# A change to a kernel

A Trainium2 kernel in raw Bass. Each change is traced through the code before it is run; then its result is given, and at the end why.

## The inputs

From the reference program:

~~~python
D_MODEL = 1024
BATCH = 1
SEQ = 256
DEPTH = 1
CHUNK = 64
N_META = 16
Q_BLOCK = 128
EPS = 1e-6
GLA_HEADS = 4
GLA_DK = 64
GLA_DV = 128
GLA_GATE_RANK = 16
GLA_TAU = 16.0
GLA_QK = GLA_HEADS * GLA_DK
GLA_VW = GLA_HEADS * GLA_DV
MLA_HEADS = 4
MLA_Q_RANK = 256
MLA_KV_RANK = 128
MLA_NOPE = 128
MLA_ROPE = 64
MLA_V = 128
MLA_OUT = MLA_HEADS * MLA_V
ROPE_BASE = 10000.0
D_MIX = GLA_VW + MLA_OUT
IN_WIDTHS = (GLA_QK, GLA_QK, GLA_VW, GLA_VW, GLA_GATE_RANK, MLA_Q_RANK, MLA_KV_RANK, MLA_ROPE)
D_IN = sum(IN_WIDTHS)
N_GROUPS = 8
EXPERTS_PER_GROUP = 8
N_EXPERTS = N_GROUPS * EXPERTS_PER_GROUP
TOP_K = 2
D_EXPERT = 512
MOE_BLOCK = 128
DEPTH_2 = 2
N_MEM = 256
N_MIXERS = 2
D_MIX_2 = D_MODEL
XA_HEADS = 4
XA_HEAD_DIM = D_MODEL // 16
D_XA = XA_HEADS * XA_HEAD_DIM
D_TOK = D_MIX_2 - D_XA
CONV_WIDTH = 3
ML_HEADS = 4
ML_HEAD_DIM = D_TOK // ML_HEADS
ML_CHUNK = 64
QK_CONV_WIDTH = 4
D_FF = 256 * int(math.ceil(8 * D_MODEL / 3 / 256))
LN_EPS = 1e-5
def setup_inputs(seed=0):
    out = dict(first_inputs(seed))
    for name, value in second_inputs(seed + 1).items():
        if name != "x":
            out[name + "_2"] = value
    return out
def setup_inputs(seed=0):
    import zlib
    import numpy as np
    out = dict(_drawn_inputs(seed))
    spreads = {}
    factors = {'gla_out_norm': 17.936,
     'mla_q_norm': 5.203,
     'mla_kv_norm': 6.314,
     'router_group_b': 33.719,
     'router_expert_b': 21.985,
     'head_norm_g_2': 29.938,
     'gla_b_a': 3.688,
     'ffn_norm': 7.242}
    for name, (base, spread) in spreads.items():
        noise = np.random.default_rng([zlib.crc32(name.encode()), seed]).standard_normal(out[name].shape)
        drawn = base * np.exp(spread * noise) if base else spread * noise
        out[name] = __import__('jax').numpy.asarray(drawn.astype(out[name].dtype))
    for name, factor in factors.items():
        out[name] = (out[name] * factor).astype(out[name].dtype)
    return out
~~~

## The kernel

This version passes the check below. Parts that the changes do not touch are left out, as marked.

~~~python
import numpy as np
from contextlib import ExitStack
import concourse.bass as bass
from concourse import mybir
F32 = mybir.dt.float32
I32 = mybir.dt.int32
ALU = mybir.AluOpType
ACT = mybir.ActivationFunctionType
AX = mybir.AxisListType
P = 128
D = 1024
KD = D // P
S = 256
TT = S // P
# ... lines 15 to 28 left out
NG, EG, NE, DE = 8, 8, 64, 512
# ... lines 30 to 38 left out
SLOTS = 8
XCHUNKS = 3 * NE
XH, XD = 4, 64
NM = 256
# ... lines 43 to 65 left out
def mid(ap, n):
    return ap.unsqueeze(2).broadcast_to([ap.shape[0], ap.shape[1], n])
def rep(ap, n):
    return ap.unsqueeze(1).broadcast_to([ap.shape[0], n, ap.shape[1]])
# ... lines 70 to 94 left out
class Front:
    def __init__(self, K, M, E, Y):
        self.K, self.M, self.E, self.Y, self.nc, self.ps, self.dram = K, M, E, Y, K.nc, K.ps, K.dram
# ... lines 98 to 106 left out
        K, M, Y, ld, dram = self.K, self.M, self.Y, self.ld, self.dram
# ... lines 108 to 158 left out
    def tensor(self, pe):
        K, M, Y, ps, ld = self.K, self.M, self.Y, self.ps, self.ld
# ... lines 161 to 167 left out
        for n in range(WARM):
            pe.matmul(ps[:, 7, 0:P], K.ident[:, :], K.ident[:, :], start=True, stop=True)
        for t in range(TT):
            pe.wait_ge(self.v_u, t + 1)
            for k in range(KD):
                i = pe.transpose(ps[:, 2 * t + k // 4, (k % 4) * P:(k % 4 + 1) * P], K.u[:, t, k * P:(k + 1) * P], K.ident[:, :])
# ... lines 174 to 176 left out
        for k in range(KD):
            i = pe.transpose(ps[:, 4, k * META:(k + 1) * META], M.uM[:, k * P:(k + 1) * P], K.ident[0:META, 0:META])
        i.then_inc(self.turned, 1)
        for n in range(WARM // 2):
            pe.matmul(ps[:, 7, 0:P], K.ident[:, :], K.ident[:, :], start=True, stop=True)
# ... lines 182 to 245 left out
        for t in range(TT):
            for pair in range(2):
                pe.transpose(ps[:, 3, t * S + pair * P:t * S + (pair + 1) * P], M.ke[:, pair, META + t * P:META + (t + 1) * P], K.ident[:, :])
        for pair in range(2):
            i = pe.transpose(ps[:, 0, pair * P:(pair + 1) * P], M.kem[:, pair, :, :].rearrange("p j t -> p (j t)"), K.ident[:, :])
# ... lines 251 to 258 left out
        for t in range(TT):
            pe.wait_ge(self.a_mla, A_MLA["qn"] if t == 0 else A_MLA["vv"])
            for k in range(KD):
                i = pe.transpose(ps[:, 4 + 2 * t + k // 4, (k % 4) * P:(k % 4 + 1) * P], Y.mem[:, t, k * P:(k + 1) * P], K.ident[:, :])
# ... lines 263 to 296 left out
        def keys(half):
            for k in range(4 * half, 4 * half + 4):
                i = pe.matmul(ps[:, 0, NM:2 * NM], Y.wkv0[:, k, 0:P], Y.memT[:, k, :], start=(k == 0), stop=(k == KD - 1))
# ... lines 300 to 315 left out
        for qt in range(TT):
            pe.wait_ge(self.v_mla, V_MLA["p0"] if qt == 0 else V_MLA["p1"])
            for hh in range(MH):
                for kt in range(qt + 1):
                    b = 6 if qt == 0 else 1 + kt
                    pe.transpose(ps[:, b, hh * P:(hh + 1) * P], M.sc[:, qt * MH + hh, META + kt * P:META + (kt + 1) * P], K.ident[:, :])
                i = pe.transpose(ps[0:META, 7 if qt == 0 else 4, hh * P:(hh + 1) * P], M.sc[:, qt * MH + hh, 0:META], K.ident[:, :])
# ... lines 323 to 346 left out
        def turn_rows(t):
            pe.wait_ge(self.v_route, V_ROUTE["h0"] + 2 * t)
            for k in range(KD):
                i = pe.transpose(ps[:, 4 + 2 * t + k // 4, (k % 4) * P:(k % 4 + 1) * P], K.h[:, t, k::KD], K.ident[:, :])
# ... lines 351 to 378 left out
    def late_memory(self, pe, q):
        Y, ps = self.Y, self.ps
        if q == 1:
            pe.wait_ge(self.ld["kv"], 80)
            for x, w in enumerate((Y.wk10, Y.wk11)):
                for k in range(KD):
                    i = pe.matmul(ps[:, 7, x * NM:(x + 1) * NM], w[:, k, :], Y.memT[:, k, :], start=(k == 0), stop=(k == KD - 1))
        elif q == 3:
            for k in range(KD):
                i = pe.matmul(ps[:, 7, 0:NM], Y.wk00[:, k, :], Y.memT[:, k, :], start=(k == 0), stop=(k == KD - 1))
# ... lines 389 to 395 left out
        K, M, ps = self.K, self.M, self.ps
        pe.wait_ge(self.v_route, V_ROUTE["cmp"])
        pe.matmul(ps[0:1, 7, 0:OVER_QUADS * QUAD], K.ones[0:NE, 0:1], M.cmp[:, :], start=True, stop=True).then_inc(self.route, 1)
    def scalar(self, a):
        K, M, Y, ps, ld, dram = self.K, self.M, self.Y, self.ps, self.ld, self.dram
# ... lines 401 to 513 left out
        for par in range(2):
            a.activation(K.memk[0:64, 2 + par, :], ps[64 * par:64 * (par + 1), 0, NM:2 * NM], ACT.Copy)
# ... lines 516 to 521 left out
    def late_memory_out(self, a, q):
        K, ps = self.K, self.ps
        a.wait_ge(self.mem, 5 + q)
        if q == 3:
            for par in range(2):
                i = a.activation(K.memk[0:64, par, :], ps[64 * par:64 * (par + 1), 7, 0:NM], ACT.Copy)
# ... lines 528 to 533 left out
    def vector(self, v):
        K, M, ps, ld = self.K, self.M, self.ps, self.ld
# ... lines 536 to 550 left out
        for t in range(TT):
            for b in range(2):
                v.wait_ge(self.turned, 2 * t + b + 1)
                v.tensor_tensor(M.uT[:, 4 * b:4 * b + 4, META + t * P:META + (t + 1) * P], natural(t, b),
                                mid(M.mixg[:, 4 * b:4 * b + 4], P), ALU.mult).then_inc(self.v_ut, 1)
        v.wait_ge(self.turned, 5)
        v.tensor_tensor(M.uT[:, :, 0:META], ps[:, 4, 0:KD * META].rearrange("p (k n) -> p k n", k=KD),
                        mid(M.mixg[:, :], META), ALU.mult).then_inc(self.v_ut, 1)
# ... lines 559 to 599 left out
        v.tensor_tensor(M.rtc[:, :, :], rq, rep(M.cos[:, META:L], 2), ALU.mult)
        for n in range(4):
            here, there = slice(HR * n, HR * (n + 1)), slice(HR * (n ^ 1), HR * (n ^ 1) + HR)
            i = v.tensor_tensor(M.rtq[here, :, :], rq[there, :, :], rep(M.sin[there, META:L], 2), ALU.mult)
# ... lines 604 to 610 left out
        for n in range(NCH):
            v.wait_ge(self.gla, GLA["u1"] if n < 2 else GLA["u3"])
            if n:
                c(v.tensor_tensor(M.st[:, n, :, :], M.st[:, n - 1, :, :], u(n), ALU.add))
                i = v.tensor_tensor(M.st[:, n, :, :], M.st[:, n, :, :], mid(M.dec[:, :, n], DV), ALU.mult)
            else:
                i = v.tensor_tensor(M.st[:, n, :, :], u(n), mid(M.dec[:, :, n], DV), ALU.mult)
# ... lines 618 to 647 left out
        for t in range(TT):
# ... lines 649 to 652 left out
            for b in range(2):
                i = v.tensor_tensor(M.rT[:, 4 * b:4 * b + 4, t * P:(t + 1) * P],
                                    ps[:, 4 + 2 * t + b, :].rearrange("p (k n) -> p k n", k=4),
                                    mid(M.fng[:, 4 * b:4 * b + 4], P), ALU.mult)
# ... lines 657 to 675 left out
        for t in range(TT):
            c(v.tensor_tensor(M.e64[:, t, :].rearrange("p (g e) -> p g e", g=NG), M.lg[:, t, NG:NG + NE].rearrange("p (g e) -> p g e", g=NG),
                              mid(M.gh[:, t, :], EG), ALU.mult))
# ... lines 679 to 685 left out
        for t in range(TT):
            for dst, one in ((M.x1, M.h1), (M.x2, M.h2)):
                i = v.tensor_tensor(dst[:, t, :].rearrange("p (g e) -> p g e", g=NG), mid(M.gh[:, t, :], EG), rep(one[:, t, :], NG), ALU.mult)
# ... lines 689 to 698 left out
        v.tensor_tensor(M.pos[:, :, :], rank, rep(M.e32[:, :], TT), ALU.add)
# ... lines 700 to 703 left out
        c(v.tensor_tensor(K.slotq[:, :, :], rep(M.first[:, :, :].rearrange("p n t -> p (n t)"), QUADS), mid(K.iotaq[:, :], 2 * TT),
                          ALU.subtract))
    def marked(self, v, pos, slot):
        K, M = self.K, self.M
# ... lines 708 to 715 left out
    def bounds(self, v):
        K, M, ps = self.K, self.M, self.ps
        c = lambda i: K.vc(v, i)
        c(v.tensor_tensor(M.gtm[:, :, :], mid(M.cnt[:, :], RANKS - 1), rep(M.i32[:, 1:RANKS], NE), ALU.is_gt))
# ... lines 720 to 724 left out
        c(v.scalar_tensor_tensor(out=M.e64[:, :, :], in0=M.hot[:, :, :], scalar=1.0 / FAR, in1=rep(M.nb[:, :], TT), op0=ALU.mult, op1=ALU.mult))
# ... lines 726 to 728 left out
        c(v.tensor_tensor(M.e64[0:NE, 0, :], M.ends[0:NE, :], K.ident[0:NE, 0:NE], ALU.mult))
# ... lines 730 to 732 left out
        K, M, ps = self.K, self.M, self.ps
        v.wait_ge(self.route, ROUTE["be"])
        v.tensor_scalar(K.table[:, 0:OVER_QUADS * QUAD], ps[0:1, 7, 0:OVER_QUADS * QUAD], float(NE - 1), None, ALU.min).then_inc(self.v_route, 1)
    def gpsimd(self, g):
        K, M = self.K, self.M
        K.pc(g, g.memset(K.ident[:, :], 0.0))
        g.affine_select(out=K.ident[:, :], in_=K.ident[:, :], compare_op=ALU.not_equal, fill=1.0, base=0, pattern=[[-1, P]],
# ... lines 740 to 754 left out
        K.pc(g, g.affine_select(out=K.earlier[:, :], in_=K.ones[:, :], compare_op=ALU.is_gt, fill=0.0, base=0, pattern=[[1, P]],
                                channel_multiplier=-1))
# ... lines 757 to 776 left out
        g.tensor_tensor(M.rg[:, :, :], M.rg[:, :, :], mid(M.gg[:, :], S), ALU.mult).then_inc(self.masked, 1)
# ... lines 778 to 786 left out
class Experts:
# ... lines 788 to 790 left out
        self.K, self.E, self.N, self.X, self.nc, self.ps = K, E, N, X, K.nc, K.ps
# ... lines 792 to 810 left out
        K, E = self.K, self.E
# ... lines 812 to 846 left out
    def tensor(self, pe):
        K, E, N, ps = self.K, self.E, self.N, self.ps
# ... lines 849 to 854 left out
        def turn_mix():
            for t in range(TT):
                i = pe.transpose(ps[:, 6, t * P:(t + 1) * P], E.mix[:, t, :], K.ident[:, :])
# ... lines 858 to 886 left out
        def combine_half(x, m):
            for t in range(TT):
                pe.matmul(ps[:, 6 - 2 * t + m, :], E.mixT[:, x, t, :], E.y[:, m * 512:(m + 1) * 512], start=True, stop=True)\
                  .then_inc(self.c_mm, 1)
        def turn_hid():
            for f in range(4):
                i = pe.transpose(ps[:, 0, f * P:(f + 1) * P], E.hid[:, f::4], K.ident[:, :])
            return i
        def combine(x, t):
            for c in range(2):
                i = pe.matmul(ps[:, 6 - 2 * t + c, :], E.mixT[:, x, t, :], E.y[:, c * 512:(c + 1) * 512], start=True, stop=True)
# ... lines 898 to 915 left out
        for q in range(QUADS):
# ... lines 917 to 927 left out
            if q == 4:
                pe.wait_ge(self.ld_ln, 80)
                pe.wait_ge(self.front.v_route, V_ROUTE["table"])
                pe.transpose(ps[:, 7, 0:104], N.lnr[:, :], K.ident[0:104, 0:104])
                pe.transpose(ps[:, 7, 104:170], N.cqr[:, :], K.ident[0:66, 0:66]).then_inc(self.ln_mm, 1)
# ... lines 933 to 979 left out
    def scalar(self, a):
        K, E, N, ps, dram = self.K, self.E, self.N, self.ps, self.K.dram
        def mix_copy(x):
            return a.activation(E.mixT[:, x, :, :], ps[:, 6, 0:TT * P].rearrange("p (t n) -> p t n", t=TT), ACT.Copy)
# ... lines 984 to 1028 left out
        K, E, N, ps = self.K, self.E, self.N, self.ps
# ... lines 1030 to 1041 left out
    def vector(self, v):
        K, E, N, ps = self.K, self.E, self.N, self.ps
# ... lines 1044 to 1052 left out
        def gathered(x, b):
            return v.tensor_tensor(E.xT[:, x, 4 * b:4 * b + 4, :], ps[:, 4 + b, :].rearrange("p (k n) -> p k n", k=4),
                                   mid(E.fng[:, 4 * b:4 * b + 4], P), ALU.mult)
# ... lines 1056 to 1145 left out
def whole(K, M, E, N, X, Y, out):
    nc, ps, sem, dram, h = K.nc, K.ps, K.sem, K.dram, K.h
# ... lines 1148 to 1151 left out
    xs = {n: sem("x_" + n) for n in ("qx", "xs_mm", "xmax", "xp", "xt_mm", "xt_out", "share", "xy_mm", "xy_out")}
# ... lines 1153 to 1165 left out
    GQ = 2 * HH + XH * XD
# ... lines 1167 to 1181 left out
    with nc.Block() as block:
# ... lines 1183 to 1220 left out
        def _(pe):
            def fill(bank, count):
                for n in range(count):
                    pe.matmul(ps[:, bank, 0:P], K.ident[:, :], K.ident[:, :], start=True, stop=True)
            def turn(j, t):
                for b in range(2):
                    pe.wait_ge(s["zn"], 4 * j + 2 * t + b + 1)
                    for k in range(4):
                        i = pe.transpose(ps[:, turned_at(j, t) + b, k * P:(k + 1) * P], h[:, t, (4 * b + k) * P:(4 * b + k + 1) * P],
                                         K.ident[:, :])
# ... lines 1231 to 1237 left out
            def ffn(n, j):
                at, t0, t1 = AT_FFN[n], slice(0, P), slice(P, S)
                def product(c, p):
                    bank, lo = GU[p]
                    bank += 4 if c % 2 == 0 else 0
                    for which in range(2):
                        i = at + 2 * c + which
                        w, m = w8(i), N.sums[:, sum_slot(n, 2 * c + which), :, :].rearrange("p j (k f) -> p j k f", k=4)
                        for k in range(4):
                            a, b = {1: (w[:, k, 0:P], N.xT[:, k, t0]), 2: (w[:, 4 + k, 0:P], N.xT[:, 4 + k, t0]),
                                    3: (m[:, 3, k, :], N.xT[:, 4 + k, t1]), 4: (w[:, 4 + k, P:FC], N.xs[:, 3, k, :]),
                                    5: (m[:, 0, k, :], N.xs[:, 0, k, :]), 6: (m[:, 1, k, :], N.xs[:, 1, k, :]),
                                    7: (m[:, 2, k, :], N.xs[:, 2, k, :])}[p]
# ... lines 1251 to 1264 left out
                def mixed(c):
                    pe.wait_ge(s["sum"], FPOS * n + 2 * c + 2)
                    for p in (3, 5, 7, 6, 4):
                        if c == 0 and p == 5:
                            pe.wait_ge(s["tx"], n + 1)
                        product(c, p)
                def down(c, p):
                    i, q = at + 2 * NFC + c, c % 4
                    w, m = w2(i), N.sums[:, sum_slot(n, 2 * NFC + c), :, :]
                    a, b = {1: (N.hT[:, c, 0, :], w[:, 0, 0:512]), 2: (N.hT[:, c, 2, :], w[:, 1, 0:512]),
                            3: (N.hs[:, q, 3, :], w[:, 1, 512:D]), 4: (N.hT[:, c, 3, :], m[:, 3, :]),
                            5: (N.hs[:, q, 0, :], m[:, 0, :]), 6: (N.hs[:, q, 1, :], m[:, 1, :]), 7: (N.hs[:, q, 2, :], m[:, 2, :])}[p]
                    mm = pe.matmul(ps[:, DB[p], :], a, b, start=(c == 0), stop=(c == NFC - 1))
                    if p == 4:
                        mm.then_inc(s["spent"], 1)
                    elif c == NFC - 1:
                        mm.then_inc(s["bank"], 1)
                def wait_down(c):
                    wait_chunk(pe, at + 2 * NFC + c)
                    pe.wait_ge(s["sum"], FPOS * n + 2 * NFC + c + 1)
                    pe.wait_ge(s["hsum"], NFC * n + c + 1)
                if n == 0:
                    fill(2, 6)
                    turn(j, 0)
                    fill(2, 5)
                first_tile(j)
                plain(0)
                turn(j, 1)
                plain(1)
                both_tiles(j)
                mixed(0)
                mixed(1)
                for c in range(2, NFC):
                    plain(c)
                    mixed(c)
                pe.wait_ge(s["post"], NFC * n + NFC - 1)
                for c in range(2):
                    wait_down(c)
                    for p in (1, 2, 6, 5):
                        down(c, p)
                pe.wait_ge(s["post"], NFC * n + NFC)
                for c in range(2):
                    for p in (3, 7, 4):
                        down(c, p)
                for c in range(2, NFC - TAIL):
                    wait_down(c)
                    for p in (1, 2, 6, 5, 3, 7, 4):
                        down(c, p)
                for c in range(NFC - TAIL, NFC):
                    wait_chunk(pe, at + 2 * NFC + c)
                for p in (1, 2, 6, 5, 3, 7, 4):
                    for c in range(NFC - TAIL, NFC):
                        if p == 6:
                            wait_down(c)
                        if p == 4 and c == NFC - 1 and n < 3:
                            turn(j + 1, 0)
                        down(c, p)
            def group(i, bank):
                wait_chunk(pe, i)
                for f2 in range(2):
                    for k in range(KD):
                        mm = pe.matmul(ps[:, bank, f2 * S:(f2 + 1) * S], w8(i)[:, k, f2 * P:(f2 + 1) * P], N.xT[:, k, :],
                                       start=(k == 0), stop=(k == KD - 1))
                mm.then_inc(s["spent"], 1)
            def tile_group(i, bank, t):
                if t == 0:
                    wait_chunk(pe, i)
                for f2 in range(2):
                    for k in range(KD):
                        mm = pe.matmul(ps[:, bank, f2 * S + t * P:f2 * S + (t + 1) * P], w8(i)[:, k, f2 * P:(f2 + 1) * P],
                                       N.xT[:, k, t * P:(t + 1) * P], start=(k == 0), stop=(k == KD - 1))
                return mm
            def scores(layer):
                pe.wait_ge(xs["qx"], 2 * (layer + 1))
                for n in range(TT * XH):
                    t, hh = divmod(n, XH)
                    mm = pe.matmul(ps[:, 4 + n // 2, (n % 2) * NM:(n % 2 + 1) * NM], X.qx[64 * layer:64 * (layer + 1), hh, t * P:(t + 1) * P],
                                   K.memk[64 * layer:64 * (layer + 1), hh, :], start=True, stop=True)
                mm.then_inc(xs["xs_mm"], 1)
            def turn_p(layer):
# ... lines 1345 to 1352 stand in the diff
                for m2 in range(2):
                    for m in range(2):
                        for par in range(2):
                            hh = 2 * m2 + par
                            mm = pe.matmul(ps[XD * par:XD * (par + 1), 4, m2 * S:(m2 + 1) * S], K.memv[:, layer, m, hh * XD:(hh + 1) * XD],
                                           X.xpT[:, hh::XH, m, :], start=(m == 0), stop=(m == 1))
                mm.then_inc(xs["xy_mm"], 1)
            def out_part(at, n, t, m):
                for k2 in range(2):
                    mm = pe.matmul(yb(t, m), X.mixT[:, 2 * OUT_K[n] + k2, t * P:(t + 1) * P], w2(at + n)[:, k2, m * 512:(m + 1) * 512],
                                   start=(n == 0 and k2 == 0), stop=(n == 3 and k2 == 1))
                if t == 1 and m == 1:
                    mm.then_inc(s["spent"], 1)
                elif n == 3:
                    mm.then_inc(s["bank"], 1)
            def out_memory(at, layer):
                wait_chunk(pe, at)
                pe.wait_ge(xs["xy_out"], layer + 1)
                for t in range(TT):
                    for m in range(2):
                        out_part(at, 0, t, m)
            def out_rest(at, tail, j):
                for t in range(TT):
                    for m in range(2):
                        if t == 1 and m == 1:
                            turn(j, 0)
                        for n in range(1, 4):
                            if t == 0 and m == 0:
                                wait_chunk(pe, at + n)
                            if m == 0:
                                tail(n, t)
                            out_part(at, n, t, m)
            def conv():
                at = AT_CONV
                first_tile(1)
                tile_group(at, 0, 0)
                turn(1, 1)
                tile_group(at + 1, 1, 0)
                both_tiles(1)
                tile_group(at, 0, 1).then_inc(s["spent"], 1)
                tile_group(at + 1, 1, 1).then_inc(s["spent"], 1)
                group(at + 2, 2)
                scores(0)
                group(at + 3, 3)
                group(at + 4, 0)
                turn_p(0)
                pe.wait_ge(cs["gate"], 1)
                group(at + 5, 1)
                pe.wait_ge(cs["pad"], 1)
                group(at + 6, 2)
                attend(0)
                pe.wait_ge(cs["gate"], 2)
                group(at + 7, 3)
                pe.wait_ge(cs["pad"], 2)
                group(at + 8, 0)
                pe.wait_ge(cs["gate"], 3)
                group(at + 9, 1)
                def tail(n, t):
                    if t == 0:
                        pe.wait_ge(cs["b"], n)
                out_memory(at + 10, 0)
                out_rest(at + 10, tail, 2)
            def lstm():
                at = AT_LSTM
                def gates(t):
                    for k in range(KD):
                        for f2 in range(2):
                            pe.matmul(ps[32 * f2:32 * f2 + HH, 0, t * P:(t + 1) * P], X.wgate[:, k, f2 * HH:(f2 + 1) * HH],
                                      N.xT[:, k, t * P:(t + 1) * P], start=(k == 0), stop=(k == KD - 1))
                pe.wait_ge(ls["gates"], 16)
                first_tile(4)
                gates(0)
                tile_group(at, 1, 0)
                turn(4, 1)
                tile_group(at + 1, 2, 0)
                both_tiles(4)
                gates(1)
                tile_group(at, 1, 1).then_inc(s["spent"], 1)
                tile_group(at + 1, 2, 1).then_inc(s["spent"], 1)
                group(at + 2, 3)
# ... lines 1433 to 1448 left out
                for t in range(TT):
                    pe.transpose(ps[:, 5, t * HH:(t + 1) * HH], X.ar[:, t * P:(t + 1) * P], K.ident[0:HH, 0:HH])
                    i = pe.transpose(ps[:, 5, 8 + t * HH:8 + (t + 1) * HH], X.em[:, t * P:(t + 1) * P], K.ident[0:HH, 0:HH])
# ... lines 1452 to 1466 left out
                PART = [(0, 1, 0), (2, 1, 64), (3, 4, 0), (5, 4, 64)]
                pe.wait_ge(ls["silu"], 10)
                pe.wait_ge(xs["xy_out"], 2)
                pe.wait_ge(ls["wt"], TT * HH)
                for st in range(TT):
                    for hh in range(HH):
                        o = ps[:, 4 + hh // 2, (hh % 2) * S:(hh % 2 + 1) * S] if st == 0 else ps[:, 6, hh * P:(hh + 1) * P]
                        A, B, lo = PART[hh]
                        pe.matmul(o, X.cv[:, 6 + A, st * P:(st + 1) * P], X.cv[:, A, st * P:S], start=True, stop=False)
# ... lines 1476 to 1495 left out
                for t in range(TT):
# ... lines 1497 to 1499 left out
                    for m in range(6):
                        i = pe.transpose(ps[:, 2 * t + m // 4, (m % 4) * P:(m % 4 + 1) * P], X.hh[:, t, m * P:(m + 1) * P], K.ident[:, :])
# ... lines 1502 to 1515 left out
        def _(a):
# ... lines 1517 to 1566 left out
            def exps(layer):
                a.wait_ge(xs["xmax"], layer + 1)
                for n in range(TT * XH):
                    a.activation(X.xp[:, n, :], ps[:, 4 + n // 2, (n % 2) * NM:(n % 2 + 1) * NM], ACT.Exp, bias=X.xmx[:, n:n + 1],
                                 scale=SC, accum_out=X.xsum[:, n:n + 1]).then_inc(xs["xp"], 1)
            def p_out(layer):
                a.wait_ge(xs["xt_mm"], layer + 1)
                a.activation(X.xpT[:, :, :, :].rearrange("p n m t -> p (n m t)"), ps[:, 4:8, :].rearrange("p b n -> p (b n)"),
                             ACT.Copy).then_inc(xs["xt_out"], 1)
# ... lines 1576 to 1627 left out
        def _(v):
# ... lines 1629 to 1759 left out
                    v.tensor_tensor(o[:, 2], b22, b12, ALU.subtract)
                    v.wait_ge(K.vc.sem, first)
                    c(v.tensor_tensor(o[:, 1], b22, o[:, 0], ALU.subtract))
                    v.tensor_tensor(o[:, 3], b21, o[:, 1], ALU.subtract).then_inc(s["sum"], 1)
            def token_sums(n, j):
                v.wait_ge(s["xt_v"], TT * (j + 1))
                v.wait_ge(s["xt_a"], TT * (j + 1))
                b11, b12, b21, b22 = N.xT[:, 0:4, 0:P], N.xT[:, 0:4, P:S], N.xT[:, 4:8, 0:P], N.xT[:, 4:8, P:S]
                first = K.vc.mark(v.tensor_tensor(N.xs[:, 0], b12, b11, ALU.subtract))
                v.tensor_tensor(N.xs[:, 2], b22, b12, ALU.subtract)
                v.wait_ge(K.vc.sem, first)
                c(v.tensor_tensor(N.xs[:, 1], b22, N.xs[:, 0], ALU.subtract))
                v.tensor_tensor(N.xs[:, 3], b21, N.xs[:, 1], ALU.subtract).then_inc(s["tx"], 1)
            def ffn(n, j):
                at = AT_FFN[n]
                def post(cc):
                    v.wait_ge(s["spent"], at + 2 * cc + 2)
                    if n or cc:
                        v.wait_ge(s["post"], NFC * n + cc)
                    if cc >= 2:
                        v.wait_ge(s["act"], NFC * n + cc - 1)
                        v.wait_ge(s["hid"], NFC * n + cc - 1)
                    base = 4 if cc % 2 == 0 else 0
                    prod = lambda p: ps[:, base + GU[p][0], GU[p][1]:GU[p][1] + 256].rearrange("p (w t) -> p w t", w=2)
                    u = lambda i: N.us[:, i, :, :]
                    o = lambda f2, t: N.cb[:, cc % 2, 2 * f2 + t, :, :]
                    v.wait_ge(s["kept"], (NFC + 1) * n + cc + 1)
                    one = N.p1[:, cc % 2, :, :]
                    u2 = K.vc.mark(v.tensor_tensor(u(0), one, prod(6), ALU.add))
                    v.tensor_tensor(o(0, 0), one, prod(2), ALU.add)
                    v.wait_ge(K.vc.sem, u2)
                    u3 = K.vc.mark(v.tensor_tensor(u(1), u(0), prod(7), ALU.add))
                    u4 = K.vc.mark(v.tensor_tensor(u(2), u(0), prod(5), ALU.add))
                    v.wait_ge(K.vc.sem, u3)
                    v.tensor_tensor(o(1, 1), u(1), prod(5), ALU.add)
                    v.wait_ge(K.vc.sem, u4)
                    v.tensor_tensor(o(0, 1), u(2), prod(3), ALU.add)
                    v.tensor_tensor(o(1, 0), u(1), prod(4), ALU.add).then_inc(s["post"], 1)
                def hidden(cc):
                    v.wait_ge(s["act"], NFC * n + cc + 1)
                    v.tensor_tensor(N.hT[:, cc, :, :], N.act[:, cc % 2, :, :], N.cb[:, cc % 2, :, 1, :], ALU.mult).then_inc(s["hid"], 1)
                def hidden_sums(cc):
                    v.wait_ge(s["hid"], NFC * n + cc + 1)
                    if cc >= 4:
                        v.wait_ge(s["spent"], at + 2 * NFC + cc - 3)
                    o, x = N.hs[:, cc % 4], N.hT[:, cc]
                    first = K.vc.mark(v.tensor_tensor(o[:, 0], x[:, 1], x[:, 3], ALU.add))
                    v.tensor_tensor(o[:, 2], x[:, 0], x[:, 1], ALU.subtract)
                    v.wait_ge(K.vc.sem, first)
                    c(v.tensor_tensor(o[:, 1], o[:, 0], x[:, 0], ALU.subtract))
                    v.tensor_tensor(o[:, 3], x[:, 2], o[:, 1], ALU.subtract).then_inc(s["hsum"], 1)
                token_sums(n, j)
                weight_sums(n, 2)
                weight_sums(n, 3)
                for cc in range(NFC):
                    post(cc)
                    weight_sums(n, 2 * cc + 4)
                    weight_sums(n, 2 * cc + 5)
                    hidden(cc)
                    if cc == 0:
                        rows(j)
                    if cc >= NFC - 2:
                        for m in range(2):
                            hidden_sums(2 * (cc - NFC + 2) + m)
                for cc in range(4, NFC):
                    weight_sums(n, 2 * NFC + cc)
                    hidden_sums(cc)
                if n == 1:
                    weight_sums(2, 0)
                    weight_sums(2, 1)
                merged(n, j + 1, 0.5 / ALPHA, at + FPOS)
            def queries(layer, bank, at):
                v.wait_ge(s["spent"], at + 1)
                src = ps[:, bank, :].rearrange("p (j t) -> p j t", j=2)
                for par in range(2):
                    v.tensor_copy(X.qx[64 * layer:64 * (layer + 1), par::2, :], src[64 * par:64 * (par + 1), :, :]).then_inc(xs["qx"], 1)
            def highest(layer):
                v.wait_ge(xs["xs_mm"], layer + 1)
                c(v.tensor_reduce(X.xmx[:, :], ps[:, 4:8, :].rearrange("p b (n m) -> p (b n) m", n=2), AX.X, ALU.max))
                v.tensor_scalar(X.xmx[:, :], X.xmx[:, :], -SC, None, ALU.mult).then_inc(xs["xmax"], 1)
# ... lines 1840 to 1846 stand in the diff
            def conv():
                at = AT_CONV
                rows(1)
                c(v.memset(X.pad[:, :, 0:QE], 0.0))
                queries(0, 0, at)
                def product(g):
                    v.wait_ge(cs["gate"], g + 1)
                    v.wait_ge(s["spent"], at + 2 * g + 3)
                    v.tensor_tensor(X.pad[:, 2 * g:2 * g + 2, E:E + S], X.cg[:, 2 * g:2 * g + 2, :],
                                    ps[:, (2 + 2 * g) % 4, :].rearrange("p (j t) -> p j t", j=2), ALU.mult).then_inc(cs["pad"], 1)
                    v.wait_ge(cs["pad"], g + 1)
                    for m in (2 * g, 2 * g + 1):
                        c(v.tensor_scalar(X.cv[:, m, :], X.pad[:, m, E:E + S], cw(m, E), None, ALU.mult))
                        for q in range(E):
                            c(v.scalar_tensor_tensor(out=X.cv[:, m, :], in0=X.pad[:, m, q:q + S], scalar=cw(m, q),
                                                     in1=X.cv[:, m, :], op0=ALU.mult, op1=ALU.add))
                def gated(g):
                    v.wait_ge(s["spent"], at + 8 + g)
                    v.tensor_tensor(X.mixT[:, 2 * g:2 * g + 2, :], X.cv[:, 2 * g:2 * g + 2, :],
                                    ps[:, (3 + g) % 4, :].rearrange("p (j t) -> p j t", j=2), ALU.mult).then_inc(cs["b"], 1)
                product(0)
                highest(0)
                shares(0)
                product(1)
                product(2)
                gated(0)
                turned_out(0)
                gated(1)
                gated(2)
                weight_sums(1, 0)
                weight_sums(1, 1)
                norm(2, 1.0 / ALPHA, at + 14)
            def lstm():
                at = AT_LSTM
                rows(4)
                queries(1, 1, at)
                v.memset(X.va[:, :, :, HD:HD + 1], 1.0)
                for hh in range(HH):
                    v.tensor_copy(X.rowsel[:, hh, :], K.ident[0:HH, hh:hh + 1].broadcast_to([HH, P]))
                v.wait_ge(s["ld_lstm"], 48)
                c(v.memset(X.pad[:, :, 0:QE], 0.0))
                c(v.tensor_scalar(X.ar[:, :], ps[0:HH, 0, 0:S], X.bg[0:HH, :], None, ALU.add))
                c(v.tensor_scalar(X.fx[:, :], ps[32:32 + HH, 0, 0:S], X.bg[32:32 + HH, :], None, ALU.add))
                v.scalar_tensor_tensor(out=X.fe[:, :], in0=X.fx[:, :], scalar=-1.0, in1=X.fx[:, :], op0=ALU.mult,
                                       op1=ALU.min).then_inc(ls["na"], 1)
                def padded(g):
                    v.wait_ge(s["spent"], at + 2 + g)
                    v.tensor_copy(X.pad[:, 2 * g:2 * g + 2, QE:QE + S], ps[:, (2 + g) % 4, :].rearrange("p (j t) -> p j t", j=2))\
                     .then_inc(ls["pad"], 1)
                    v.wait_ge(ls["pad"], g + 1)
                    for m in (2 * g, 2 * g + 1):
                        c(v.tensor_scalar(X.cv[:, m, :], X.pad[:, m, QE:QE + S], qw(m, QE), None, ALU.mult))
                        for q in range(QE):
                            i = v.scalar_tensor_tensor(out=X.cv[:, m, :], in0=X.pad[:, m, q:q + S], scalar=qw(m, q),
                                                       in1=X.cv[:, m, :], op0=ALU.mult, op1=ALU.add)
                            if m % 2 == 0 or q < QE - 1:
                                c(i)
                    i.then_inc(ls["conv"], 1)
                def values(n):
                    v.wait_ge(s["spent"], at + 8 + n)
                    for t in range(TT):
                        lo = n * FC
                        while lo < (n + 1) * FC:
                            hh, off = divmod(lo, HD)
                            m = min(HD - off, (n + 1) * FC - lo)
                            i = v.tensor_copy(X.va[:, t, hh, off:off + m], ps[:, n, t * FC + lo - n * FC:t * FC + lo - n * FC + m])
                            lo += m
                    i.then_inc(ls["va"], 1)
                padded(0)
                v.wait_ge(ls["lf"], 1)
                c(v.scalar_tensor_tensor(out=X.fx[:, :], in0=X.fx[:, :], scalar=0.0, in1=X.fe[:, :], op0=ALU.min, op1=ALU.subtract))
                c(v.tensor_tensor_scan(X.fe[:, :], K.ones4[:, :], X.fx[:, :], 0.0, ALU.mult, ALU.add))
                c(v.tensor_tensor(X.ar[:, :], X.ar[:, :], X.fe[:, :], ALU.subtract))
                v.tensor_tensor_scan(X.Mr[:, :], X.ar[:, :], X.ar[:, :], 0.0, ALU.max, ALU.max).then_inc(ls["row"], 1)
                v.wait_ge(ls["row"], 1)
                v.tensor_tensor(X.em[:, :], X.fe[:, :], X.Mr[:, :], ALU.add).then_inc(ls["em_in"], 1)
                highest(1)
                padded(1)
                shares(1)
                padded(2)
# ... lines 1927 to 1952 left out
                c(v.tensor_tensor(hv, num[:, :, 0:HD], mid(den, HD), ALU.mult))
# ... lines 1954 to 1967 left out
                for t in range(TT):
                    v.wait_ge(ls["y_mm"], t + 1)
                    v.tensor_copy(X.mixT[:, 0:4, t * P:(t + 1) * P], ps[:, 2 * t, :].rearrange("p (m t) -> p m t", m=4))
                    v.tensor_copy(X.mixT[:, 4:6, t * P:(t + 1) * P], ps[:, 2 * t + 1, 0:2 * P].rearrange("p (m t) -> p m t", m=2))\
# ... lines 1972 to 2006 left out
def place(nc, into, prefix, at, end, **shapes):
    for name, (shape, dt) in shapes.items():
        into.tiles[name] = nc.alloc_sbuf_tensor_at(prefix + name, list(shape), dt, offset=at)
        at += -(-int(np.prod(shape[1:])) * 4 // 32) * 32
        assert at <= end, (name, at - end)
    return at
def f(*shape):
    return (shape, F32)
def network(nc, dram, out):
    K = Kit()
    K.nc, K.dram = nc, dram
    with ExitStack() as ctx:
        K.sem = lambda name: ctx.enter_context(nc.semaphore(name))
        K.vc, K.ac, K.pc = Chain(K.sem("v_chain")), Chain(K.sem("a_chain")), Chain(K.sem("p_chain"))
        K.ps = ctx.enter_context(nc.psum_tensor("banks", [P, 8, 512], F32))
        base = -(-nc.sbuf_base // 32) * 32
        size = (nc.sbuf_usable_end - base) // 128 * 128
        ctx.enter_context(nc.sbuf_tensor("arena", [P, size // 4], F32))
        end = base + size
        c0 = place(nc, K, "c_", base, end, ident=f(P, P), ones=f(P, P), earlier=f(P, P), iota=f(P, P), iota_i=((P, P), I32), eps=f(P, 4),
                   iotaq=f(P, QUADS), h=f(P, TT, D), ones4=f(HH, S))
        c1 = place(nc, K, "c_", c0, end, memk=f(P, XH, NM))
        at = place(nc, K, "c_", c1, end, memv=f(P, 2, TT, XH * XD))
        N, E, M, X, Y = Kit(), Kit(), Kit(), Kit(), Kit()
        at = place(nc, N, "n_", at, end, lnT=f(P, 170), stats=f(P, TT, 2, 6), mv=f(P, TT, 2), root=f(P, TT), ss=f(P, 2, TT), warm=f(P, 1))
        at = place(nc, K, "k_", at, end, gate=f(P, 2, TT), slot=f(P, 2, TT), slotq=f(P, QUADS, 2 * TT),
                   table=((1, OVER_QUADS * QUAD + 1), I32))
        work = place(nc, E, "e_", at, end, fng=f(P, KD))
        A = end - SLOTS * 16384
        T = [A + n * 16384 for n in range(SLOTS)]
        place(nc, E, "e_", A, end, W=f(P, SLOTS, 4 * D))
        place(nc, X, "x_", A, T[4], ring=f(P, RING, KD * FC))
        low = place(nc, K, "k_", work, A, u=f(P, TT, D))
        E.arrived = [K.sem(f"e_arrived{n}") for n in range(SLOTS)]
        M.fng = E.fng
        place(nc, M, "p_", T[0], T[1], Wk=f(P, KD, GH * DK), Wq=f(P, KD, GH * DK))
        place(nc, M, "p_", T[1], T[2], Wa=f(P, KD, ROPE + RANK), Wlat=f(P, KD, QR + KVR))
        place(nc, M, "p_", T[2], T[3], Wv=f(P, KD, GH * DV))
        place(nc, M, "p_", T[3], T[4], Wr=f(P, KD, GH * DV))
        place(nc, K, "k_", T[4], T[6], wout=f(P, KD, D))
        place(nc, M, "p_", T[6], end, hM=f(META, D), uM=f(META, D), uT=f(P, KD, L), qT=f(P, 2, S), kT=f(P, 2, L), gx=f(P, 2, L), ge=f(P, 2, L),
              gl=f(P, 2, L), gb=f(P, 2, L), keep=f(P, 2, L))
        place(nc, M, "q_", T[0], T[1], kn=f(P, MH, L), qn=f(P, MH, S), vv=f(P, TT, MH * MV))
        place(nc, M, "q_", T[1], T[2], sc=f(P, TT * MH, L), ke_t=f(P, TT, 2, S), kem_t=f(P, S), vvM=f(META, MH * MV))
        place(nc, M, "q_", T[2], T[3], pTa=f(P, MH, S), pTb=f(P, MH, P), pTm=f(META, MH, S), att=f(P, TT, GH, P))
        place(nc, M, "q_", T[3], T[4], sq=f(P, GH, S), rinv=f(P, GH, S), yT=f(P, KD, S))
        place(nc, Y, "y_", T[6], T[7], wkv0=f(P, KD, 384))
        place(nc, Y, "y_", work, low, mem=f(P, TT, D))
        place(nc, M, "q_", work, low, st=f(P, NCH, 2, DV))
        place(nc, M, "p_", c0, c1, junk=f(P, D))
        place(nc, M, "p_", c1, c1 + 4096, sqkv=f(P, L), krS=f(ROPE, L), rt=f(ROPE, L))
        w0 = place(nc, M, "w_", low, A, v=f(P, TT, GH * DV), qz=f(P, 2, 2, S))
        w1 = place(nc, M, "w_", w0, A, wqn=f(P, 2, MH, NOPE))
        w2 = place(nc, M, "w_", w1, A, vM=f(P, GH * DV), kem=f(P, 2, 4, 2 * META))
        w3 = place(nc, M, "w_", w2, A, wqr=f(P, 2, MH, ROPE), wqs=f(P, 2, MH, ROPE), wkvb=f(P, 1024), cos=f(P, L), sin=f(P, L), qlT=f(P, 2, S),
                   kvT=f(P, L))
        k0 = low + 35 * 1024 + 512
        place(nc, M, "w_", k0 - 2624, k0, wr=f(P, KD, NG + NE), br=f(P, NG + NE))
        place(nc, M, "p_", w3, k0 - 2624, sqql=f(P, 2, S), alT=f(RANK, L))
        w4 = place(nc, M, "w_", k0, A, ke=f(P, 2, L), krz=f(ROPE + 1, 2, L))
        w5 = place(nc, M, "w_", w4, A, wa2=f(RANK, GH * DK), inv128=f(P, P), inv256=f(P, P),
                   mixg=f(P, KD), ba=f(P, 2), gg=f(P, GH), qg=f(P, 2), kvg=f(P, 1), ss=f(P, TT), rs=f(P, TT), ssM=f(META, 1), rsM=f(META, 1),
                   dec=f(P, 2, NCH + 1), mx=f(P, TT * MH), rsum=f(P, TT * MH), warm=f(P, 1))
        place(nc, Y, "y_", w5, A, memT=f(P, KD, NM))
        place(nc, Y, "y_", w5 - 20480, w5, wk00=f(P, KD, P), wk10=f(P, KD, P), wk11=f(P, KD, P), wv1=f(P, KD, 256))
        place(nc, M, "q_", low, w0, rT=f(P, KD, S))
        place(nc, M, "q_", w0, w1, rg=f(P, GH, S))
        place(nc, M, "p_", k0, w4, rk=f(P, L), rq=f(P, S))
        place(nc, M, "q_", k0, w4, junk2=f(P, D))
        place(nc, M, "p_", w5, A, rtq=f(P, 2, S), rtc=f(P, 2, S))
        place(nc, M, "q_", w2, w3, qr=f(ROPE + 1, MH, S))
        n0 = place(nc, E, "e_", low, A, one=f(P, 4, TT, P), pick=f(P, TT, P), mix=f(P, TT, P), mixT=f(P, 2, TT, P))
        n1 = place(nc, E, "e_", n0, A, act=f(P, DE), hid=f(P, DE), xT=f(P, 2, KD, P), hT=f(P, 4, P))
        place(nc, E, "e_", n0, n1, y=f(P, D))
        late = w5 - 12288
        place(nc, M, "r_", n0, n0 + 2048, lg=f(P, TT, NG + NE), t0=f(P, TT), t1=f(P, TT), ge8=f(P, TT, NG), tmp8=f(P, TT, EG), gh=f(P, TT, NG),
              gp=f(P, TT), sel=f(P, TT, EG), m1=f(P, TT), m2=f(P, TT), h1=f(P, TT, EG), h2=f(P, TT, EG), ee=f(P, TT))
        place(nc, M, "r_", n0 + 2048, n0 + 4096, cnt=f(P, NE), nb=f(P, NE), ends=f(P, NE), first=f(P, 2, TT))
        place(nc, M, "r_", n0 + 8192, late - 8192, e64=f(P, TT, NE), x1=f(P, TT, NE), x2=f(P, TT, NE), hot=f(P, TT, NE),
              gtm=f(P, NE, RANKS - 1), i8=f(P, TT, EG), i8i=((P, TT, EG), I32), i32=f(P, RANKS), i32i=((P, RANKS), I32), e32i=((P, NE), I32),
              ecol=f(NE, 1), cmp=f(NE, OVER_QUADS * QUAD), pos=f(P, TT, NE), e32=f(P, NE), off=f(P, NE))
        place(nc, N, "n_", w5 - 12288, w5, lnr=f(104, P), cqr=f(66, P))
# ... lines 2089 to 2095 stand in the diff
        place(nc, X, "x_", n1, A - 4096, act=f(P, 2, 4, P), cb=f(P, 2, 4, 2, P), us=f(P, 3, 2, P), xs=f(P, 4, 4, P), p1=f(P, 2, 2, P))
        place(nc, X, "x_", xe, A - 4096, hs=f(P, 4, 4, P))
        place(nc, X, "x_", n1 + 4096, A - 4096, ud=f(P, 3, 512), pd=f(P, 512))
        place(nc, X, "x_", T[4], end, sums=f(P, SUMS, 4, 512), hT=f(P, NFC, 4, P))
        place(nc, X, "x_", T[4], end, xp=f(P, TT * XH, NM), xpT=f(P, TT * XH, 2, P), pad=f(P, 12, S + QW - 1), cv=f(P, 12, S),
              qkh=f(64, 4, S), rowsel=f(HH, HH, P), wt=f(P, TT, HH, S), va=f(P, TT, HH, HD + 1))
        N.xT, N.b, N.act, N.hT, N.cb, N.us, N.xs, N.ud, N.sums, N.hs, N.p1, N.pd = X.xT, X.b, X.act, X.hT, X.cb, X.us, X.xs, X.ud, X.sums, X.hs, X.p1, X.pd
        X.hh = X.pad[:, :, :].rearrange("p i t -> p (i t)")[:, 0:TT * TOK].rearrange("p (t n) -> p t n", t=TT)
        X.cg = X.wt[:, :, :, :].rearrange("p a b t -> p (a b) t")[:, 0:6, :]
        N.junk = E.one[:, :, :, :].rearrange("p n t k -> p (n t k)")
        whole(K, M, E, N, X, Y, out)
_INS = ['x', 'meta_tokens', 'mix_norm', 'w_in', 'gla_w_a2', 'gla_b_a', 'gla_out_norm', 'mla_q_norm', 'mla_w_qb',
        'mla_kv_norm', 'mla_w_kvb', 'w_out', 'ffn_norm', 'router_group_w', 'router_group_b', 'router_expert_w',
        'router_expert_b', 'expert_w_gate', 'expert_w_up', 'expert_w_down', 'final_norm', 'mem_2', 'ln_g_2', 'ln_b_2',
        'ffn_w_gate_2', 'ffn_w_up_2', 'ffn_w_down_2', 'w_kv_mem_2', 'w_out_2', 'w_in_conv_2', 'conv_w_2', 'w_in_mlstm_2',
        'b_gates_2', 'qk_conv_w_2', 'head_norm_g_2']
def rotary_tables():
    pos = np.concatenate([META + np.arange(S), np.arange(META)]).astype(np.float32)
    inv = (10000.0 ** (-np.arange(0, ROPE, 2) / ROPE)).astype(np.float32)
    ang = (inv[:, None] * pos[None, :]).astype(np.float32).astype(np.float64)
    c, s = np.cos(ang).astype(np.float32), np.sin(ang).astype(np.float32)
    return np.concatenate([c, c]), np.concatenate([s, -s])
def kernel(**inputs):
    import concourse.bacc as bacc
    from concourse.bass_utils import run_bass_kernel_spmd
    nc = bacc.Bacc("TRN2", target_bir_lowering=False, num_devices=1)
    arrays = {name: np.ascontiguousarray(inputs[name]) for name in _INS}
    arrays["rope_cos"], arrays["rope_sin"] = rotary_tables()
    dram = {name: nc.dram_tensor("in_" + name, a.shape, mybir.dt.from_np(a.dtype), kind="ExternalInput").ap()
            for name, a in arrays.items()}
    out = nc.dram_tensor("out_x", (S, D), F32, kind="ExternalOutput").ap()
    network(nc, dram, out)
    r = run_bass_kernel_spmd(nc, [{"in_" + name: a for name, a in arrays.items()}], core_ids=[0])
    return r.results[0]["out_x"].reshape(1, S, D)
~~~

## The check

Each version is built for the chip and then run in the instruction-level simulator with its race detector on. The run must end, and the outputs must be finite and agree with the reference within bounds. A version can fail by a data race, a semaphore race, a deadlock, NaN or inf, wrong values, a read of memory that it has not written, or a refusal by the build. The simulator fills memory that was never written with NaN and refuses most reads of bytes that still belong to an earlier tile. The race detector takes semaphore waits and drains, with what follows from them, as order. Queue order serves between TensorE's matmuls and transposes, except in the row-tile case below; on another engine it does not order a compute instruction's write after an earlier compute instruction's read, whatever the distance. It also counts as data races, when nothing orders them, two engines on one PSUM bank and 32-partition quadrant, reads included; two matmuls from different row tiles of one tiling mode into one bank and quadrant; and two Pool instructions in which different Q7 cores both read or both write the same 16 partitions, the cores being counted from each operand's start partition. A wait on an engine's compute instruction covers its earlier compute instructions. Most reads of SBUF or PSUM bytes last written under another tensor's name are refused, padding included.

## Change 1, to the kernel above

~~~diff
--- before.py
+++ after.py
@@ -1345,8 +1345,8 @@
                 pe.wait_ge(xs["share"], layer + 1)
                 for n in range(TT * XH):
                     for m in range(2):
-                        i = pe.matmul(ps[:, 4 + n // 2, ((n % 2) * 2 + m) * P:((n % 2) * 2 + m + 1) * P],
-                                      X.xp[:, n, m * P:(m + 1) * P], X.share[:, n, :], start=True, stop=True)
+                        i = pe.transpose(ps[:, 4 + n // 2, ((n % 2) * 2 + m) * P:((n % 2) * 2 + m + 1) * P],
+                                         X.xp[:, n, m * P:(m + 1) * P], K.ident[:, :])
                 i.then_inc(xs["xt_mm"], 1)
             def attend(layer):
                 pe.wait_ge(xs["xt_out"], layer + 1)
@@ -1840,7 +1840,7 @@
             def shares(layer):
                 v.wait_ge(xs["xp"], TT * XH * (layer + 1))
                 c(v.reciprocal(X.xsum[:, :], X.xsum[:, :]))
-                v.tensor_tensor(X.share[:, :, :], rep(K.ident[:, :], TT * XH), mid(X.xsum[:, :], P), ALU.mult).then_inc(xs["share"], 1)
+                v.tensor_tensor(X.xp[:, :, :], X.xp[:, :, :], mid(X.xsum[:, :], NM), ALU.mult).then_inc(xs["share"], 1)
             def turned_out(layer):
                 v.wait_ge(xs["xy_mm"], layer + 1)
                 v.tensor_copy(X.mixT[:, 6:8, :], ps[:, 4, :].rearrange("p (m t) -> p m t", m=2)).then_inc(xs["xy_out"], 1)
@@ -2089,7 +2089,7 @@
         place(nc, N, "n_", A - 4096, A, g=f(P, D))
         n1 = place(nc, X, "x_", low, A, b=f(P, D))
         place(nc, X, "x_", work, low, xT=f(P, KD, S))
-        xe = place(nc, X, "x_", n1, A - 4096, mixT=f(P, KD, S), qx=f(P, XH, S), share=f(P, TT * XH, P),
+        xe = place(nc, X, "x_", n1, A - 4096, mixT=f(P, KD, S), qx=f(P, XH, S),
               og=f(P, TT, TOK), room=f(P, 6, P), xmx=f(P, TT * XH), xsum=f(P, TT * XH), wgate=f(P, KD, 2 * HH), bg=f(32 + HH, 1), hg=f(P, TOK))
         place(nc, X, "x_", xe, A - 4096, fx=f(HH, S), fe=f(HH, S),
               ar=f(HH, S), Mr=f(HH, S), em=f(HH, S), col=f(P, 16), den=f(P, TT * HH, 1), hst=f(P, 8, 6), hmv=f(P, 8, 2), hrs=f(P, 8))
~~~

### Trace

1. The diff, hunk by hunk.
 - `turn_p`: eight heads times two halves of `pe.matmul` against `X.share` become `pe.transpose` against `K.ident`, into banks 4 to 7. `xt_mm` keeps its increment.
 - `shares`: the product now lands in `X.xp`, in place, with `mid(X.xsum, NM)`. `share` keeps its increment.
 - `place`: `share` (8·128·4 = 4096 bytes) goes, so `og`, `room`, `xmx`, `xsum`, `wgate`, `bg`, `hg` and `xe` move down 4096 bytes.

2. Is the arithmetic the same? The old output for head n, half m was xp[:, half].T @ diag(1/xsum), which gives [key, query] = xp[query, key]/xsum[query]. The new one scales each query row and then transposes it, giving the same entry. Query is the partition in both `xp` and `xsum`. Only rounding can differ.

3. Are shapes and operands legal? `X.xp` is [128, 8, 256] and `mid(X.xsum, NM)` is [128, 8, 256]; both are fp32 in SBUF from partition 0. The transpose input is [128, 128] with a [128, 128] identity. First trip n=0, m=0: bank 4, columns 0:128. Middle n=3, m=1: bank 5, 384:512. Last n=7, m=1: bank 7, 384:512. Each output stays in one bank. These addresses match the ones that `p_out` copies.

4. Does the vector engine see finished exponentials? `v.wait_ge(xs["xp"], TT * XH * (layer + 1))` asks for 8, then 16. `exps` adds one for each of eight activations, and these write both `xp` and `xsum`. The reciprocal is wrapped in `c(...)`, so its result is waited for before the product. The input and output of the product are identical addresses, not a shifted overlap.

5. Can the PE read unscaled rows? `pe.wait_ge(xs["share"], layer + 1)` stands before the loop, and the increment sits on the product itself. That wait covers the new write to `xp`.

6. Can layer 1's `exps` overwrite `xp` while layer 0 still uses it? It waits for `xmax` at 2, whose increment, on a compute instruction, follows layer 0's product on the vector queue; a wait on an engine's compute instruction covers earlier compute instructions of that engine. The PE read of layer 0 was already passed through `xt_mm`, which `p_out` waits for on the scalar engine. Closed.

7. `xp` shares T[4] with `sums`. Could `weight_sums(1, 0)` on the vector engine overwrite bytes that the new product still reads? Between them `turned_out(0)` waits for `xy_mm`. The PE reached that after waiting for `share`, so completion of the product is implied.

8. New addresses, with n1 = low + 4096: `mixT` n1+0, `qx` +8192, `og` +12288 to 24576, `room` to 27648, `xmx` 27648, `xsum` 27680, `wgate` 27712 to 27968, `bg` to 28000, `hg` to 31072 = `xe`. The FFN set adds 4096+8192+3072+8192+2048 = 25600. Do preloaded gates collide with it? `wgate` starts at 27712, above 25600, and `hs` starts at `xe`. They do not.

9. `og` now touches `us` and still touches `xs`; `room` now touches the last 1024 bytes of `p1`. The uses of `og` are left out. Any use inside `lstm` lies between FFN 2 and FFN 3, which their product and matmul waits separate, but the exact lines cannot be checked.

10. Older tenants: k0 = low+36352, w4 = low+40704, w5 = low+43200. So `lnr` is low+30912 to 31424 and `cqr` to low+31936; `wk11` ends at low+35008. New `wgate` is low+31808 to 32064, overlapping `cqr`; `hg` overlaps `wk11` and a little of `wv1`. `cqr` is read at q == 4. The old `wgate` and `hg` lay inside `wv1` (low+35008 to 43200), so their loads already had to follow that weight's last read. The load lines and the `wv1` reads are left out. `xmx` and `xsum` also meet `cqr`, yet are first written in `conv`, well after the expert phase.

11. `hs` and `fx` move down together to low+35168, still above `hg`, and the space used shrinks. No printed line outside the hunks names `X.share`.

12. The arithmetic and every printed synchronization edge hold. The riskiest new access is the in-place write of `xp`, closed by `pe.wait_ge(xs["share"], layer + 1)`. The remaining exposure is a gate load issued early over `cqr`, or an unseen use of `room`; nothing printed shows either. The forecast is a pass.

Verdict before the run: it passes the check (chance of passing: 76 in 100).

### Result

The version read memory that it had not written, or went out of bounds.

~~~text
RuntimeError: Attempt to read data for sbuf tensor x_xs_227 (id: 185) accessed memory that's potentially conflicting with
  - x_bg_212 (line 2009, 
~~~

## Trying a fix

The message says that a read of `x_xs_227` meets bytes that belong to `x_bg_212`; it is cut after `line 2009`, the allocation in `place`. From n1, `act`, `cb` and `us` take 4096 + 8192 + 3072 bytes, so `xs` spans 15360 to 23552 and `p1` ends at 25600. With `TOK` 768, `og` takes 6144 bytes. Dropping `share` therefore puts `wgate` at 21568, `bg` at 21824 and `hg` at 21856 to 24928, over `xs` and `p1`. Step 8 counted `og` twice as large. `hs`, placed from `xe` = 24928, also meets `p1`. With `share`, `xmx` began exactly at 25600. A repair can keep the small tensors and `xe` above `p1`; starting `og` at n1 + 16384 does that, and also keeps the old overlaps of `og` and `room`.

~~~diff
--- before.py
+++ after.py
@@ -2090,5 +2090,6 @@
         n1 = place(nc, X, "x_", low, A, b=f(P, D))
         place(nc, X, "x_", work, low, xT=f(P, KD, S))
-        xe = place(nc, X, "x_", n1, A - 4096, mixT=f(P, KD, S), qx=f(P, XH, S),
+        place(nc, X, "x_", n1, A - 4096, mixT=f(P, KD, S), qx=f(P, XH, S))
+        xe = place(nc, X, "x_", n1 + 16384, A - 4096,
               og=f(P, TT, TOK), room=f(P, 6, P), xmx=f(P, TT * XH), xsum=f(P, TT * XH), wgate=f(P, KD, 2 * HH), bg=f(32 + HH, 1), hg=f(P, TOK))
         place(nc, X, "x_", xe, A - 4096, fx=f(HH, S), fe=f(HH, S),
~~~

Every surviving tensor returns to its address in the passing kernel: `og` at 16384, `xmx` at 25600, `bg` at 25920 and `xe` at 29024 from n1. `share` stays removed, and its 4096 bytes become a hole under `us` and `xs`. The space total is the old one, so the asserts hold. The remaining risk is the in-place product on `xp`, which the failed run may not have reached; its waits through `xp`, `share` and `xt_mm` look complete. Chance of passing: 93 in 100.

The patched version passed the check.

The run confirms that restoring the offsets clears the fault and that the in-place product on `xp` passes; the patched version was not run on a chip. The patch cures the overlap and adds no order. It gives up the reuse of the 4096 bytes, which stay a hole in this run. Starting only `xmx` and its followers at n1 + 25600 is another place to mend, though `og` and `room` would then move and no run tested that.

## Why change 1 failed

The check's rule decides: most reads of bytes last written under another tensor's name are refused. Before the change, only the size of `share` kept the gate constants past the FFN set.

A chip would be harmed too (not run): the shared bytes are real data, so a load landing between the sums and their last read corrupts `xs`, and one landing before them loses the gate bias to `token_sums`. The load lines are left out; by the check's rule, the refused read of `xs` means that bytes it shares with `bg` were last written under that name.

The trace in hindsight. Step 8 went wrong: "`og` +12288 to 24576". `og=f(P, TT, TOK)` ends at 18432; the width 768 follows from `D_TOK` and from six 128-column transposes of `X.hh`. Every later offset was 6144 too high, and "They do not" rested on that.

Step 9 is also false about `room`, which lies in `xs`, not `p1`; what it says of `og` is true. Step 10 is false in its overlaps: the new `wgate` is at low+25664, inside `wk00`, and its named overlap with `cqr` does not exist. The new `xmx` and `xsum` (low+25600 to 25664) also lie in `wk00`, not `cqr`, and the new `hg` (low+25952 to 29024) lies in `wk00` and `wk10`, not in `wk11` or `wv1`. The old `wgate` (low+29760) lay in `wk10`, not `wv1`; the old `hg` (low+30048 to 33120) lay in `wk10` and `wk11`.

Step 11 put `hs` at low+35168. It starts at low+29024 and overlaps the last 672 bytes of `p1`, which no step saw; the patched version does not have that overlap. The message shows nothing of its effect. Step 12 repeats the false overlap with `cqr` and names that as the remaining exposure; the exposure was the gate constants over `xs` and `p1`. A harmless slip is in step 1: its "eight heads" are four heads in each of two query tiles.

To carry over. When a tensor is removed from a hand-placed run or changes size, recompute in bytes every tensor that moves, and compare it with each overlay on those bytes, all counted from one base. A preloaded constant may be safe only because the dead tensor held it beyond another phase's scratch.
